# A change to a kernel

A Trainium2 kernel in raw Bass. Each change is traced through the code before it is run; then its result is given, and at the end why.

## The inputs

From the reference program:

~~~python
D_MODEL = 1024
BATCH = 1
SEQ = 512
DEPTH = 2
HEAD_DIM = 64
MLA_HEADS = 6
MLA_NOPE = 64
MLA_ROPE = 32
MLA_V = 64
MLA_Q_LORA = 256
MLA_KV_LORA = 128
NSA_HEADS = 6
NSA_KV_HEADS = 2
NSA_GROUP = NSA_HEADS // NSA_KV_HEADS
NSA_BRANCHES = 3
CMP_LEN = 32
CMP_STRIDE = 16
CMP_HIDDEN = 128
SEL_LEN = 64
SEL_TOPK = 16
WINDOW = 512
SB_HEADS = 4
D_MIX = MLA_HEADS * MLA_V + NSA_HEADS * HEAD_DIM + SB_HEADS * HEAD_DIM
D_FF = 2816
ROPE_THETA = 500000.0
PARTIAL_ROT = HEAD_DIM // 4
Q_BLOCK = 128
EPS = 1e-6
NEG_INF = -1e30
FORCE_SCORE = 1e4
NSA_KV_W = NSA_KV_HEADS * HEAD_DIM
IN_WIDTHS = (MLA_Q_LORA, MLA_KV_LORA, MLA_ROPE,
             NSA_HEADS * HEAD_DIM,
             NSA_KV_W, NSA_KV_W, NSA_KV_W, NSA_KV_W, NSA_KV_W, NSA_KV_W,
             NSA_HEADS * NSA_BRANCHES,
             SB_HEADS * HEAD_DIM, SB_HEADS * HEAD_DIM, SB_HEADS * HEAD_DIM)
D_IN = sum(IN_WIDTHS)
DEPTH_2 = 1
CHUNK = 128
GM_GROUPS = 8
GM_GROUP_DIM = 64
WINDOW_2 = 128
Q_HEADS = 8
def setup_inputs(seed=0):
    out = dict(first_inputs(seed))
    for name, value in second_inputs(seed + 1).items():
        if name != "x":
            out[name + "_2"] = value
    return out
def setup_inputs(seed=0):
    import zlib
    import numpy as np
    out = dict(_drawn_inputs(seed))
    spreads = {}
    factors = {'mla_q_norm': 5.514,
     'mla_kv_norm': 4.479,
     'nsa_gate_bias': 4.326,
     'nsa_cmp_pos_k': 8.0,
     'ffn2_norm': 2.926,
     'attn_norm_g_2': 3.288,
     'gm_v_norm_g_2': 6.896,
     'gm_b_spatial_2': 6.128,
     'attn_sinks_2': 61.112,
     'ffn_norm_g_2': 2.679,
     'router_group_b_2': 3.308,
     'router_expert_b_2': 32.913}
    for name, (base, spread) in spreads.items():
        noise = np.random.default_rng([zlib.crc32(name.encode()), seed]).standard_normal(out[name].shape)
        drawn = base * np.exp(spread * noise) if base else spread * noise
        out[name] = __import__('jax').numpy.asarray(drawn.astype(out[name].dtype))
    for name, factor in factors.items():
        out[name] = (out[name] * factor).astype(out[name].dtype)
    return out
~~~

## The kernel

This version passes the check below. Parts that the changes do not touch are left out, as marked.

~~~python
from contextlib import ExitStack
import numpy as np
import concourse.bass as bass
from concourse import mybir
ALU = mybir.AluOpType
ACT = mybir.ActivationFunctionType
AX = mybir.AxisListType
F32 = mybir.dt.float32
P = 128
S = 512
D = 1024
KC = D // P
TB = S // P
# ... lines 14 to 17 left out
FS = 256
GC = 0.7978845608028654
HD = 64
C_CQ, C_CKV, C_KR, C_NQ, C_KC, C_VC, C_KS, C_VS, C_KW, C_VW, C_G, C_SQ, C_SK, C_SV, C_END = (
    int(v) for v in np.cumsum([0, 256, 128, 32, 384, 128, 128, 128, 128, 128, 128, 18, 256, 256, 256]))
_CONST = {}
_CN = 0
for _name, _n in (("ident", 128), ("ones", 128), ("negones", 128), ("negtri", 128), ("causal", 128),
# ... lines 26 to 32 stand in the diff
    t = np.zeros((P, _CN), np.float32)
    def put(name, a):
        a = np.asarray(a, np.float32)
        t[:a.shape[0], _CONST[name][0]:_CONST[name][0] + a.shape[1]] = a
    r = np.arange(P)
# ... lines 38 to 65 left out
    put("desc4", np.tile(4.0 - np.arange(4), (P, 1)))
    put("desc16", np.tile(16.0 - np.arange(16), (P, 1)))
# ... lines 68 to 73 left out
    nf = np.maximum(dist, 1).astype(np.float32)
    large = 16 + (np.log(nf / np.float32(16)) / np.float32(np.log(8.0)) * np.float32(16)).astype(np.int32)
    bucket = np.where(dist < 16, dist, np.minimum(large, 31))
    rows = np.zeros((32, 384), np.float32)
    for j in range(384):
# ... lines 79 to 84 stand in the diff
    [("cq", 0, 0, "act"), ("cq", 1, 0, "act"), ("ckv", 0, 1, "act"), ("kr", 0, 1, "act")]
    + [("nq", 0, 2, "act"), ("nq", 1, 2, "act"), ("nq", 2, 3, "act"), ("kc", 0, 3, "act")]
    + [("vc", 0, 4, "act"), ("ks", 0, 4, "act"), ("vs", 0, 5, "act"), ("kw", 0, 5, "act")]
# ... lines 88 to 105 left out
NSL = D_FF // FS
# ... lines 107 to 121 left out
UNITS = []
# ... lines 123 to 125 left out
        for _b in br:
            UNITS.append((_kind, _h, _i, _b, _b == br[0], _b == br[-1]))
NU = len(UNITS)
# ... lines 129 to 135 stand in the diff
        up_step(i * 2 + 1, 1)
        down_step(i * 2, 0, False)
        up_step(i * 2 + 2, 0)
# ... lines 139 to 143 left out
def build(nc, a, out):
    with ExitStack() as ctx:
        def sb(name, shape):
            return ctx.enter_context(nc.sbuf_tensor(name, shape, F32))
        def sem(name):
            return ctx.enter_context(nc.semaphore(name))
        const = sb("const", [P, _CN])
        def cst(name, rows=P, lo=0, hi=None):
            c0, c1 = _CONST[name]
            return const[0:rows, c0 + lo:(c1 if hi is None else c0 + hi)]
        ident = cst("ident")
        x_T = sb("x_T", [P, KC, S])
        h_T = sb("h_T", [P, KC, S])
        o_T = sb("o_T", [P, KC, S])
        slot = [sb(f"weights{s}", [P, 2048]) for s in range(3)]
        hid = sb("hid", [P, 4, S])
        et = sb("exp_tile", [P, 2, S])
        rt = sb("recip_tile", [P, S])
        lora = sb("lora", [P, 4, S])
        rstd = sb("rstd", [P, S])
        arena = sb("arena", [P, 18000])
        probs = sb("probs", [P, 3, S])
        probs_T = sb("probs_T", [P, 2, S])
# ... lines 167 to 180 left out
        sinks = sb("sinks", [P, 8])
        rel = sb("rel", [32, 8])
        bs = sb("bs", [8, P])
        rw = sb("rw", [P, KC, 20])
        rb = sb("rb", [P, 20])
# ... lines 186 to 192 stand in the diff
            n = int(np.prod(dims))
            v = arena[:, off[0]:off[0] + n]
# ... lines 195 to 207 left out
        sv = view(TB, 256)
# ... lines 209 to 217 left out
        sig_b = o_T
        bias_t = view(8, 256)
        gv = view(S)
        ab_T = view(8, S)
        assert off[0] <= 18000, off[0]
# ... lines 223 to 229 stand in the diff
        sb_bank = [score[0:3], [score[3], turn[0], turn[1]]]
        sb_a = [lora, probs]
        sb_e = q6
        def sb_cols(t, j, lo, hi):
            b, o = SB_PLACE[j]
# ... lines 235 to 241 stand in the diff
        small_loaded = sem("small_loaded")
        acc_full = sem("acc_full")
        acc_free = [sem(f"acc_free{i}") for i in range(2)]
        x_final = sem("x_final")
        squared = sem("squared")
# ... lines 247 to 250 left out
        gu_full = sem("gu_full")
        sig_ready = sem("sig_ready")
        hid_done = sem("hid_done")
# ... lines 254 to 289 left out
        rel_stored = sem("rel_stored")
        bias_loaded = sem("bias_loaded")
# ... lines 292 to 299 stand in the diff
            return l * per_layer + n
        B1, BM, B2 = 0, T_FF, T_FF + T_MIX
        F1, FM, F2 = 0, T_FF, T_FF + T_MIX - NHD
        TG = 4 * NSL
        def full_at(l, base, n):
            return at(l, TLF, base + n + 1)
        def mix_full(l, n):
            return full_at(l, FM, n if n <= T_LIN else n - NHD)
        def free_at(l, base, n):
            return at(l, TL // 2, base // 2 + n // 2 + 1)
        def gu_at(l, base, n):
            return at(l, TG, base + n + 1)
# ... lines 312 to 324 left out
        x_gate = a["expert_w_gate_2"].rearrange("a e (c p) f -> (a e) p c f", p=P)
        x_up = a["expert_w_up_2"].rearrange("a e (c p) f -> (a e) p c f", p=P)
        x_down = a["expert_w_down_2"].rearrange("a e (c p) f -> (a e) p c f", p=P)
        def s3(s, c, n):
            return slot[s][:, 0:c * n].rearrange("p (c n) -> p c n", n=n)
        SECOND = ([("u", 0), ("u", 256), ("v", 0), ("v", 256), ("q", 0), ("q", 256), ("kv", 0)]
# ... lines 331 to 333 left out
        SEC_DMAS = [4 if n == "q" else 1 for n, _ in SECOND]
        NSEC = len(SECOND)
        SEC_T = ([("u", c, c // 2) for c in range(4)]
# ... lines 337 to 339 left out
                 + [("wst", b, None) for b in range(2)]
                 + [("sv", c, None) for c in range(4)]
                 + [("swa", h, None) for h in range(8)]
# ... lines 343 to 349 stand in the diff
        LAST2 = {ld: j for j, (_, _, ld) in enumerate(SEC_T) if ld is not None}
# ... lines 351 to 357 stand in the diff
            sp.dma_start(const[:, :], a["const"]).then_inc(params_loaded, 16)
            sp.dma_start(x_in, x_tok).then_inc(x_loaded, 16)
            with nc.allow_non_contiguous_dma(reason="small parameter vectors, once"):
                for i, name in enumerate(("ffn1_norm", "mix_norm", "ffn2_norm")):
# ... lines 362 to 375 left out
                sp.dma_start(gbias[:, :, :],
                             a["nsa_gate_bias"].partition_broadcast(P)).then_inc(params_loaded, 16)
                sp.dma_start(sinks[:, :],
                             a["attn_sinks_2"][0].partition_broadcast(P)).then_inc(params_loaded, 16)
                sp.dma_start(rel[:, :], a["rel_bias_2"]).then_inc(params_loaded, 16)
                sp.dma_start(bs[:, :], a["gm_b_spatial_2"][0]).then_inc(params_loaded, 16)
                sp.dma_start(rb[:, 0:4], a["router_group_b_2"][0].partition_broadcast(P)).then_inc(params_loaded, 16)
                sp.dma_start(rb[:, 4:20], a["router_expert_b_2"][0].rearrange("g e -> (g e)")
                             .partition_broadcast(P)).then_inc(params_loaded, 16)
# ... lines 385 to 390 left out
            def ffn(l, ph):
                gub, fb = ph * 2 * NSL, (F1, F2)[ph]
# ... lines 393 to 472 left out
            sp.wait_ge(x_final, KC * 3 * DEPTH)
            sp.dma_start(ws_n, a["gm_w_spatial_2"][0].rearrange("g t s -> t g s")).then_inc(ws_loaded, 16)
            sp.dma_start(gv, a["gm_v_norm_g_2"][0].partition_broadcast(P)).then_inc(ws_loaded, 16)
            for n, (name, c0) in enumerate(SECOND):
                s = n % 3
                if n < 2:
                    sp.wait_ge(gu_full, gu_at(L, 0, 0))
                elif n == 2:
                    sp.wait_ge(acc_full, full_at(L, 0, 0))
                else:
                    sp.wait_ge(acc_full, full_at(L, 0, full2(LAST2[n - 3] + 1)))
                if name == "q":
                    for c in range(2):
                        for g in range(2):
                            h = c0 // 128 + c + 4 * g
                            sp.dma_start(s3(s, KC, 256)[:, :, 128 * c + 64 * g:128 * c + 64 * g + 64],
                                         w_in2[:, :, 1024 + HD * h:1024 + HD * h + HD]).then_inc(w_loaded[s], 16)
                elif name in ("pa", "pb"):
                    sp.dma_start(s3(s, 4, 512), (w_pa if name == "pa" else w_pb)[:, :, c0:c0 + 512]
                                 ).then_inc(w_loaded[s], 16)
                elif name == "wo":
                    sp.dma_start(s3(s, KC, 256), w_out2[:, :, c0:c0 + 256]).then_inc(w_loaded[s], 16)
                else:
                    first = {"u": 0, "v": 512, "kv": 1536, "gate": 1792}[name]
                    sp.dma_start(s3(s, KC, 256), w_in2[:, :, first + c0:first + c0 + 256]
                                 ).then_inc(w_loaded[s], 16)
                if n == 6:
                    sp.wait_ge(relrow_ready, 1)
                    sp.dma_start(rel_dram, rrow.unsqueeze(1).broadcast_to([8, P, 384])).then_inc(rel_stored, 16)
# ... lines 502 to 536 stand in the diff
            sp.wait_ge(y_stored, 16 * TB)
        N_PARAMS = 16 * (1 + 3 * DEPTH + 4 + 2 * DEPTH + 11)
        L = DEPTH
        OUT_HEADS = [("mla", h) for h in range(6)] + [("nsa", h) for h in range(6)]
        ROPES = ([(q6[0:96, h, :], "mla", ("uq", h)) for h in range(6)]
# ... lines 542 to 561 left out
        def taken(eng, l, base, n):
            eng.wait_ge(acc_free[n % 2], free_at(l, base, n + 2))
        def unit_info(n):
            kind, h, i, br, first, last = UNITS[n]
# ... lines 566 to 598 left out
        def _(pe):
            mm = nc.tensor.matmul
            def acc_wait(l, base, n):
                pe.wait_ge(acc_free[n % 2], free_at(l, base, n))
                return acc[n % 2]
            def slot_wait(s, l, n_dmas):
                pe.wait_ge(w_loaded[s], at(l, 16 * SLOT_DMAS[s], 16 * n_dmas))
            def norm(k):
                pe.wait_ge(summed, k + 1)
# ... lines 608 to 614 stand in the diff
                        for w in range(2):
                            if c == 0:
                                slot_wait(w, l, dma_base[w] + sl + 1)
                            for kc in range(KC):
                                if isinstance(sl, int) and sl + c + w == 0:
                                    pe.wait_ge(h_ready, k * KC + kc + 1)
                                m = mm(score[2 * w + c][:, :], s3(w, KC, FS)[:, kc, c * P:(c + 1) * P],
                                       h_T[:, kc, :], start=kc == 0, stop=kc == KC - 1)
                        m.then_inc(gu_full, 1)
                def down(sl, par, last):
                    slot_wait(2, l, dma_base[2] + sl + 1)
                    pe.wait_ge(hid_done, at(l, TG, gub + sl * 2 + 4))
                    for c in range(KC):
                        pe.wait_ge(acc_free[c % 2], at(l, TL // 2, free_base // 2 + sl * (KC // 2) + c // 2 + 1))
                        for j in range(2):
                            m = mm(acc[c % 2][:, :], s3(2, 2, D)[:, j, c * P:(c + 1) * P],
                                   hid[:, 2 * par + j, :], start=j == 0, stop=j == 1)
                        m.then_inc(acc_full, 1)
                run_slices(pe, n, up, down)
# ... lines 634 to 684 left out
            def mix(l):
                for n, (name, i, ld, who) in enumerate(MIX):
# ... lines 687 to 738 left out
                    elif name == "rope":
                        t, kind, _ = ROPES[i]
# ... lines 741 to 751 left out
                    elif name in ("xs_k", "xs_v"):
                        src = nk[:, 0 if name == "xs_k" else 3, :]
                        pick = cst("ident", lo=i * HD, hi=(i + 1) * HD)
# ... lines 755 to 789 left out
                def sb_values(h):
                    r = slice((h % 2) * HD, (h % 2) * HD + HD)
                    ps = acc_wait(l, BM, T_LIN + NHD + h)
# ... lines 793 to 796 left out
                    m.then_inc(acc_full, 1)
# ... lines 798 to 807 left out
                for c in range(KC):
                    ld = W_OUT0 + c // 2
                    slot_wait(ld % 3, l, NSL + sum(MIX_DMAS[ld % 3:ld + 1:3]))
                    ps = acc_wait(l, BM, T_HEAD + c)
                    linear(ps, ld % 3, 256, (c % 2) * P, P, o_T, KC).then_inc(acc_full, 1)
            pe.sem_inc(acc_free[0], 1)
            pe.sem_inc(acc_free[1], 1)
# ... lines 815 to 820 stand in the diff
                if c >= 2:
                    pe.wait_ge(x_final, c - 1)
                for b in range(TB):
                    m = nc.tensor.transpose(turn[c % 2][:, b * P:(b + 1) * P], x_in[:, b, c * P:(c + 1) * P], ident)
                m.then_inc(xt_full, 1)
            pe.wait_ge(x_final, KC)
# ... lines 827 to 838 left out
            for n, (name, i, ld) in enumerate(SEC_T):
                if ld is not None:
                    s = ld % 3
                    slot_wait(s, L, sum(SEC_DMAS[s:ld + 1:3]))
# ... lines 843 to 854 left out
                if (name, i) == ("pa", 0):
                    taken(pe, L, 0, T2["swa", 6])
                    taken(pe, L, 0, T2["swa", 7])
                if (name, i) == ("wo", 0):
                    pe.wait_ge(merged_ready, KC)
# ... lines 860 to 867 stand in the diff
                elif name == "v":
                    m = by_token(ps, s, 256, 0, 256, (2 * (i % 2), 2 * (i % 2) + 1))
                elif name == "k":
                    m = linear(ps, s, 256, 0, P, h_T, KC)
# ... lines 872 to 884 left out
                elif name in ("pa", "pb"):
                    m = linear(ps, s, 512, (i % 4) * P, P, ab_T if name == "pa" else ab_T[:, 4:8, :], 4)
                elif name == "wo":
                    m = linear(ps, s, 256, (i % 2) * P, P, sig_a, KC)
                elif name == "route":
                    for b in range(TB):
# ... lines 891 to 901 stand in the diff
                if n >= 2:
                    pe.wait_ge(y_ready, n - 1)
                for c in range(4):
                    m = nc.tensor.transpose(turn[n % 2][:, c * P:(c + 1) * P],
# ... lines 906 to 908 left out
        def _(act):
            fn = nc.scalar.activation
            def norm(k):
                for c in range(KC):
                    act.wait_ge(x_final, k * KC + c + 1)
                    fn(h_T[:, c, :], x_T[:, c, :], ACT.Square).then_inc(squared, 1)
# ... lines 915 to 917 left out
                fn(rstd[:, :], rstd[:, :], ACT.Exp, scale=-0.5).then_inc(rstd_ready, 1)
            def slices(l, gub, n):
                def up(sl, par):
                    for c in range(2):
                        act.wait_ge(gu_full, gu_at(l, gub, sl * 2 + c + 1))
                        fn(et[:, c, :], score[c][:, :], ACT.Exp, scale=-1.0).then_inc(sig_ready, 1)
                run_slices(act, n, up, lambda *x: None)
            def attend(l, per, u0, n_units, info, fr, fbase, head0, dest, sink):
                def exps(n):
                    u = info(n)
                    w, st = u["w"], n % 4
                    act.wait_ge(max_ready, at(l, per, u0 + n + 1))
                    if n >= 3 and not sink:
                        act.wait_ge(t_full, at(l, per, u0 + n - 2))
# ... lines 932 to 1031 left out
            for n, (name, i, ld) in enumerate(SEC_T):
                if name in ("u", "v", "q", "k", "vtok", "gate"):
                    act.wait_ge(acc_full, full_at(L, 0, full2(n + 1)))
# ... lines 1035 to 1037 left out
                    elif name == "v":
                        b, hf = i % 2, i // 2
# ... lines 1040 to 1049 left out
                    m.then_inc(acc_free[n % 2], 1)
                if name == "gate" and i < 8:
                    act.wait_ge(gelu_pre, 2 * L + i + 1)
                    fn(probs[:, i % 2, :], probs[:, i % 2, :], ACT.Exp, scale=-2 * GC).then_inc(gelu_exp, 1)
                if name == "gate" and i == 10:
                    act.wait_ge(ln_pre, 1)
                    fn(lnst[:, 2, :], lnst[:, 1, :], ACT.Ln, scale=1.0 / 512, bias=eps[:, :])
                    act.drain()
                    fn(lnst[:, 3, :], lnst[:, 2, :], ACT.Exp, scale=-0.5).then_inc(ln_rstd, 1)
                if (name, i) == ("swa", 0):
# ... lines 1060 to 1070 stand in the diff
                fn(y_out[:, n // 2, (n % 2) * S:(n % 2 + 1) * S], turn[n % 2][:, :], ACT.Copy).then_inc(y_ready, 1)
        @block.vector
        def _(dve):
            V = nc.vector
            def norm(k, dest=h_T):
                dve.wait_ge(rstd_ready, k + 1)
                for c in range(KC):
                    V.scalar_tensor_tensor(dest[:, c, :], x_T[:, c, :], gains[:, bass.ds(k, 1), c:c + 1][:, 0, :],
                                           rstd[:, :], ALU.mult, ALU.mult).then_inc(h_ready, 1)
                    if dest is x_T:
                        dve.drain().then_inc(x_final, 1)
                        square_sum(k + 1, c - 1)
            def square_sum(k, c):
                if 1 <= c < KC - 1:
                    dve.wait_ge(squared, k * KC + c + 1)
# ... lines 1086 to 1092 stand in the diff
                        V.tensor_scalar(et[:, c, :], et[:, c, :], 1.0, None, ALU.add)
                        dve.drain()
                        V.reciprocal(rt[:, :], et[:, c, :])
# ... lines 1096 to 1106 stand in the diff
                    for c in range(KC):
                        dve.wait_ge(acc_full, full_at(l, base, sl * KC + c + 1))
                        V.scalar_tensor_tensor(x_T[:, c, :], acc[c % 2][:, :], coef, x_T[:, c, :],
                                               ALU.mult, ALU.add).then_inc(acc_free[c % 2], 1)
                        if last:
                            dve.drain().then_inc(x_final, 1)
                            square_sum(k, c - 1)
                def step(sl, par):
                    up(sl, par, (0,))
                    down(sl - 1, 1 - par, False)
                    up(sl, par, (1,))
                up(0, 0)
                with dve.Fori(0, (n - 1) // 2) as i:
                    step(i * 2 + 1, 1)
                    step(i * 2 + 2, 0)
                if n % 2 == 0:
                    step(n - 1, 1)
                down(n - 1, (n - 1) % 2, True)
            def attend(l, per, u0, n_units, info, sink):
                def maxima(n):
# ... lines 1127 to 1129 left out
                    dve.wait_ge(s_full, at(l, per, u0 + n + 1))
                    if sink:
                        if n >= 3:
                            dve.wait_ge(t_full, at(l, per, u0 + n - 2))
# ... lines 1134 to 1179 left out
            def mix(l):
                for n, (name, i, ld, who) in enumerate(MIX):
# ... lines 1182 to 1202 left out
                    elif name == "rope":
                        t, kind, _ = ROPES[i]
# ... lines 1205 to 1271 left out
            def route(n, ps):
                V.tensor_tensor(lg[:, :, :], ps[:, 0:80].rearrange("p (b g) -> p b g", g=20),
                                rb[:, :].unsqueeze(1).broadcast_to([P, TB, 20]), ALU.add
                                ).then_inc(acc_free[n % 2], 1)
# ... lines 1276 to 1286 left out
                first_max(rx[:, 5, :, :], 2, rx[:, 6, :, :], "desc16", 16, 3, rx[:, 7, :, :])
                V.tensor_scalar(rx[:, 8, :, :], rx[:, 7, :, :], NEG, None, ALU.mult)
                dve.drain()
# ... lines 1290 to 1295 stand in the diff
                V.tensor_reduce(rx[:, 12, :, 6:7], rx[:, 1, :, 0:4], AX.X, ALU.add)
                dve.wait_ge(route_exp, 2)
                V.tensor_scalar(rx[:, 12, :, 7:8], rx[:, 11, :, 0:1], 1.0, None, ALU.add)
# ... lines 1299 to 1308 left out
                V.tensor_tensor(comb[:, :, :], rx[:, 6, :, :], rx[:, 8, :, :], ALU.add).then_inc(comb_done, 1)
            V.memset(eps[:, :], EPS).then_inc(eps_ready, 1)
            dve.wait_ge(params_loaded, N_PARAMS)
            for c in range(KC):
                dve.wait_ge(xt_full, c + 1)
                V.tensor_copy(x_T[:, c, :], turn[c % 2][:, :]).then_inc(x_final, 1)
# ... lines 1315 to 1326 left out
            V.tensor_tensor(rrow, turn[0][0:8, 0:384], cst("window_row", rows=8), ALU.add).then_inc(relrow_ready, 1)
# ... lines 1328 to 1358 left out
            for b in range(TB):
                m = V.scalar_tensor_tensor(vtok[:, b, :], vtok[:, b, :], lnst[:, 3, b:b + 1], gv, ALU.mult, ALU.mult)
# ... lines 1361 to 1367 stand in the diff
                    t = (sig_a if i < 8 else sig_b)[:, i % 8, :]
                    V.tensor_scalar(t, t, 1.0, None, ALU.add)
                    dve.drain()
                    V.reciprocal(t, t)
                elif name == "wst":
                    V.tensor_tensor(ws_T[:, 4 * i:4 * i + 4, :], ps[:, :].rearrange("p (g t) -> p g t", t=P),
                                    cst("tril").unsqueeze(1).broadcast_to([P, 4, P]), ALU.mult
                                    ).then_inc(acc_free[n % 2], 1)
                elif name == "sv":
                    V.tensor_tensor(ab_T[:, i, :], ps[:, :], u_T[:, i, :], ALU.mult).then_inc(acc_free[n % 2], 1)
# ... lines 1378 to 1380 left out
                elif name == "pa":
                    V.tensor_tensor(sig_a[:, i, :], ps[:, :], sig_a[:, i, :], ALU.mult).then_inc(acc_free[n % 2], 1)
                elif name == "pb":
                    dve.drain()
                    V.tensor_tensor(rt[:, :], ps[:, :], sig_b[:, i, :], ALU.mult).then_inc(acc_free[n % 2], 1)
                    dve.drain()
                    V.tensor_tensor(sig_a[:, i, :], sig_a[:, i, :], rt[:, :], ALU.add).then_inc(merged_ready, 1)
                elif name == "wo":
                    V.tensor_tensor(x_T[:, i, :], ps[:, :], x_T[:, i, :], ALU.add).then_inc(acc_free[n % 2], 1)
                    dve.drain().then_inc(x_final, 1)
                    square_sum(3 * L + 2, i - 1)
                    if i == KC - 1:
# ... lines 1393 to 1401 stand in the diff
    from concourse.bass_utils import run_bass_kernel_spmd as run
    nc = bacc.Bacc("TRN2", target_bir_lowering=False, num_devices=1)
# ... lines 1404 to 1413 left out
~~~

## The check

Each version is built for the chip and then run in the instruction-level simulator with its race detector on. The run must end, and the outputs must be finite and agree with the reference within bounds. A version can fail by a data race, a semaphore race, a deadlock, NaN or inf, wrong values, a read of memory that it has not written, or a refusal by the build. The simulator fills memory that was never written with NaN and refuses most reads of bytes that still belong to an earlier tile.

## Change 1, to the kernel above

~~~diff
--- before.py
+++ after.py
@@ -26,7 +26,7 @@
                   ("strict", 128), ("tril", 128), ("r_mla", 96), ("r_nsa", 128), ("cos_mla", 512),
                   ("sin_mla", 512), ("cos_nsa", 512), ("sin_nsa", 512), ("cmp_mask", 4 * 31),
                   ("cmp_valid", 4), ("desc4", 4), ("desc16", 16), ("group_rows", 4 * 128),
-                  ("bucket_rows", 384), ("window_row", 384)):
+                  ("bucket_rows", 384), ("window_row", 384), ("iota", 512), ("slot_number", 4)):
     _CONST[_name] = (_CN, _CN + _n)
     _CN += _n
 def constant_table():
@@ -79,6 +79,8 @@
         if ok[j]:
             rows[bucket[j], j] = 1.0
     put("bucket_rows", rows)
+    put("iota", np.tile(np.arange(S), (P, 1)))
+    put("slot_number", r[:, None] + P * np.arange(S // P)[None, :])
     put("window_row", np.tile(np.where(ok, 0.0, NEG), (8, 1)))
     return t
 MIX = (
@@ -129,7 +131,7 @@
 NSA_HALF = lambda h: (h // 3, h % 3)
 SWA_UNITS = [(h, i) for h in range(8) for i in range(TB)]
 NX = 16
-MOE_SLICES = NX * 2
+XF = 512
 def run_slices(eng, n, up_step, down_step):
     up_step(0, 0)
     with eng.Fori(0, (n - 1) // 2) as i:
@@ -186,7 +188,10 @@
         lg = sb("lg", [P, TB, 20])
         rx = sb("rx", [P, 14, TB, 16])
         comb = sb("comb", [P, TB, 16])
-        comb_T = sb("comb_T", [16, S])
+        member = sb("member", [P, TB, 16])
+        rank = sb("rank", [P, TB, 16])
+        passes = sb("passes", [P, 2])
+        n_passes = ctx.enter_context(nc.sbuf_tensor("n_passes", [P, 1], mybir.dt.int32))
         eps = sb("eps", [P, 1])
         off = [0]
         def view(*dims):
@@ -223,7 +228,18 @@
         ws_T = lora[:, 0:2, :].rearrange("p a (b c) -> p (a b) c", c=P)
         ws_n = lora[:, 2:4, :].rearrange("p a (b c) -> p (a b) c", c=P)
         rrow = rt[0:8, 0:384]
-        cb = probs_T
+        big = [arena[:, k * 4096:(k + 1) * 4096].rearrange("p (c f) -> p c f", f=XF) for k in range(4)]
+        xg_w, xu_w = [big[0], big[2]], [big[1], big[3]]
+        xd = ([t[:, :].rearrange("p (c d) -> p c d", d=D) for t in slot]
+              + [h_T[:, 0:4, :].rearrange("p a b -> p (a b)").rearrange("p (c d) -> p c d", d=D)])
+        xd_w = [xd[0:2], xd[2:4]]
+        h_tok = o_T[:, :, :].rearrange("p a b -> p (a b)").rearrange("p (b d) -> p b d", d=D)
+        mine_T = [h_T[:, 4 + 2 * q:6 + 2 * q, :].rearrange("p a (c t) -> p (a c) t", t=P) for q in range(2)]
+        pick = [lora[:, q, :].rearrange("p (b t) -> p b t", t=P) for q in range(2)]
+        place = [lora[:, 2 + q, :] for q in range(2)]
+        rows = [probs_T[:, :, :], arena[:, 16384:16384 + 2 * S].rearrange("p (a t) -> p a t", t=S)]
+        rows_T = hid[0:16, 2:4, :]
+        xhid, xhid_T, y_slot = hid[:, 0, :], hid[:, 1, :], hid[:, 2:4, :]
         acc = [ctx.enter_context(nc.psum_tensor(f"acc{i}", [P, S], F32)) for i in range(2)]
         score = [ctx.enter_context(nc.psum_tensor(f"score{i}", [P, S], F32)) for i in range(4)]
         turn = [ctx.enter_context(nc.psum_tensor(f"turn{i}", [P, S], F32)) for i in range(2)]
@@ -235,7 +251,7 @@
             return t[:, b, o + lo:o + hi]
         SB_BANKS = ((0, S), (1, S), (2, 2 * P))
         rel_dram = nc.dram_tensor("rel_scratch", [8, P, 384], F32, kind="Internal").ap()
-        comb_dram = nc.dram_tensor("comb_scratch", [16, S], F32, kind="Internal").ap()
+        rows_dram = nc.dram_tensor("rows_scratch", [16, 2, S], F32, kind="Internal").ap()
         params_loaded = sem("params_loaded")
         x_loaded = sem("x_loaded")
         w_loaded = [sem(f"w_loaded{s}") for s in range(3)]
@@ -292,8 +308,29 @@
         merged_ready = sem("merged_ready")
         route_pre = sem("route_pre")
         route_exp = sem("route_exp")
-        comb_stored = sem("comb_stored")
-        cb_loaded = [sem(f"cb_loaded{i}") for i in range(2)]
+        rows_stored = sem("rows_stored")
+        member_ready = sem("member_ready")
+        rank_ready = sem("rank_ready")
+        passes_ready = sem("passes_ready")
+        htok_full = sem("htok_full")
+        htok_ready = sem("htok_ready")
+        xgate_loaded = [sem(f"xgate_loaded{i}") for i in range(2)]
+        xup_loaded = [sem(f"xup_loaded{i}") for i in range(2)]
+        xdown_loaded = [sem(f"xdown_loaded{i}") for i in range(2)]
+        rows_loaded = [sem(f"rows_loaded{i}") for i in range(2)]
+        pick_ready = sem("pick_ready")
+        gathered = sem("gathered")
+        mine_ready = sem("mine_ready")
+        xgu_full = sem("xgu_full")
+        xsig_ready = sem("xsig_ready")
+        xhid_ready = sem("xhid_ready")
+        xhid_turned = sem("xhid_turned")
+        xhidt_ready = sem("xhidt_ready")
+        xdown_full = sem("xdown_full")
+        yslot_ready = sem("yslot_ready")
+        place_ready = sem("place_ready")
+        scattered = sem("scattered")
+        scatter_taken = sem("scatter_taken")
         y_ready = sem("y_ready")
         y_stored = sem("y_stored")
         def at(l, per_layer, n):
@@ -343,7 +380,7 @@
                  + [("pa", c, 15 + c // 4) for c in range(8)]
                  + [("pb", c, 17 + c // 4) for c in range(8)]
                  + [("wo", c, 19 + c // 2) for c in range(8)]
-                 + [("route", 0, None), ("combt", 0, None)])
+                 + [("route", 0, None), ("rank", 0, None), ("combt", 0, None), ("rankt", 0, None)])
         NT2 = len(SEC_T)
         assert NT2 % 2 == 0 and NSEC % 3 == 2
         T2 = {(n, i): j for j, (n, i, _) in enumerate(SEC_T)}
@@ -351,7 +388,6 @@
         SWA0 = T2["swa", 0]
         def full2(n):
             return n - max(0, min(n - SWA0, 8))
-        BMOE, FMOE = NT2, NT2 - 8
         block = ctx.enter_context(nc.Block())
         @block.sync
         def _(sp):
@@ -502,35 +538,41 @@
                     sp.wait_ge(rel_stored, 16)
                     sp.dma_start(bias_t, bass.AP(rel_dram.tensor, 127, [[383, P], [384 * P, 8], [1, 256]])
                                  ).then_inc(bias_loaded, 16)
-            sp.wait_ge(acc_free[T2["combt", 0] % 2], free_at(L, 0, T2["combt", 0] + 2))
-            sp.dma_start(comb_dram, comb_T[:, :]).then_inc(comb_stored, 16)
-            sp.wait_ge(comb_stored, 16)
-            def x_ups(e, half, sl):
-                par = half
-                for s, w in ((0, x_gate), (1, x_up)):
-                    if not isinstance(sl, int) or sl > 0:
-                        sp.wait_ge(gu_full, gu_at(L, 0, sl * 2))
-                    else:
-                        sp.wait_ge(acc_full, full_at(L, 0, full2(LAST2[NSEC - 2 + s] + 1)))
-                    sp.dma_start(s3(s, KC, FS), w[e][:, :, half * FS:(half + 1) * FS]).then_inc(w_loaded[s], 16)
-                if not isinstance(sl, int) or sl > 1:
-                    sp.wait_ge(hid_done, L * TG + 2 + sl * 2 - 2)
-                sp.dma_start(cb[:, par, :], comb_dram[bass.ds(e, 1), :][0].partition_broadcast(P)).then_inc(cb_loaded[par], 16)
-            def x_downs(e, half, sl):
-                if not isinstance(sl, int) or sl > 0:
-                    sp.wait_ge(acc_full, full_at(L, FMOE, sl * KC))
-                else:
-                    sp.wait_ge(acc_full, full_at(L, 0, full2(LAST2[NSEC - 3] + 1)))
-                sp.dma_start(s3(2, 2, D), x_down[e][:, 2 * half:2 * half + 2, :]).then_inc(w_loaded[2], 16)
-            x_ups(0, 0, 0)
-            x_ups(0, 1, 1)
-            x_downs(0, 0, 0)
-            with sp.Fori(0, NX - 1) as i:
-                x_ups(i + 1, 0, i * 2 + 2)
-                x_downs(i, 1, i * 2 + 1)
-                x_ups(i + 1, 1, i * 2 + 3)
-                x_downs(i + 1, 0, i * 2 + 2)
-            x_downs(NX - 1, 1, MOE_SLICES - 1)
+            sp.wait_ge(acc_full, full_at(L, 0, full2(T2["wo", KC - 1] + 1)))
+            def x_weights(e, n, q):
+                sp.wait_ge(xgu_full, n + 1)
+                sp.dma_start(xg_w[q], x_gate[e]).then_inc(xgate_loaded[q], 16)
+                sp.dma_start(xu_w[q], x_up[e]).then_inc(xup_loaded[q], 16)
+            def x_rest(e, n, q):
+                sp.wait_ge(xdown_full, n + 1)
+                for t in range(2):
+                    sp.dma_start(xd_w[q][t], x_down[e][:, 2 * t:2 * t + 2, :]).then_inc(xdown_loaded[q], 16)
+                sp.wait_ge(place_ready, n + 1)
+                sp.dma_start(rows[q],
+                             rows_dram[bass.ds(e, 1)][0].partition_broadcast(P)).then_inc(rows_loaded[q], 16)
+            x_weights(0, 0, 0)
+            for q in range(2):
+                n = T2["combt" if q == 0 else "rankt", 0]
+                sp.wait_ge(acc_free[n % 2], free_at(L, 0, n + 2))
+            sp.dma_start(rows_dram, rows_T).then_inc(rows_stored, 16)
+            sp.wait_ge(rows_stored, 16)
+            sp.wait_ge(htok_ready, 2 * TB)
+            sp.wait_ge(passes_ready, 1)
+            n_p = sp.value_load(n_passes[0:1, 0:1], min_val=1, max_val=TB)
+            x_rest(0, 0, 0)
+            x_weights(1, 1, 1)
+            x_rest(1, 1, 1)
+            with sp.Fori(2, NX // 2 + 1) as i:
+                for q in range(2):
+                    x_weights(i * 2 + (q - 2), i * 2 + (q - 2), q)
+                    x_rest(i * 2 + (q - 2), i * 2 + (q - 2), q)
+            with sp.If(n_p > 1):
+                with sp.Fori(1, n_p) as ps_:
+                    with sp.Fori(1, NX // 2 + 1) as i:
+                        n = sp.snap(ps_ * NX + i * 2)
+                        for q in range(2):
+                            x_weights(i * 2 + (q - 2), n + (q - 2), q)
+                            x_rest(i * 2 + (q - 2), n + (q - 2), q)
             for b in range(TB):
                 sp.wait_ge(y_ready, 2 * b + 2)
                 sp.dma_start(y_tok[:, b, :], y_out[:, b, :]).then_inc(y_stored, 16)
@@ -608,7 +650,7 @@
                 mm(turn[0][:, :], cst("ones"), h_T[:, 0, :], start=True, stop=False)
                 pe.wait_ge(squared, k * KC + KC)
                 mm(turn[0][:, :], cst("ones"), h_T[:, KC - 1, :], start=False, stop=True).then_inc(ssq_full, 1)
-            def slices(l, base, free_base, gub, dma_base, n, k, per=1):
+            def slices(l, base, free_base, gub, dma_base, n, k):
                 def up(sl, par):
                     for c in range(2):
                         pe.wait_ge(hid_done, at(l, TG, gub + sl * 2 + c + 1))
@@ -815,6 +857,11 @@
             pe.sem_inc(acc_full, 1)
             pe.sem_inc(gu_full, 1)
             pe.sem_inc(hid_done, 2)
+            pe.sem_inc(mine_ready, 1)
+            pe.sem_inc(xgu_full, 2)
+            pe.sem_inc(xdown_full, 2)
+            pe.sem_inc(place_ready, 2)
+            pe.sem_inc(scatter_taken, 2)
             pe.wait_ge(params_loaded, N_PARAMS)
             pe.wait_ge(x_loaded, 16)
             for c in range(KC):
@@ -860,8 +907,20 @@
                 if name == "route":
                     norm(3 * L + 2)
                     pe.wait_ge(h_ready, KC * (3 * L + 3))
+                if name == "rank":
+                    for j in range(2 * TB):
+                        b, hf = j // 2, j % 2
+                        if j >= 2:
+                            pe.wait_ge(htok_ready, j - 1)
+                        for c in range(4):
+                            m = nc.tensor.transpose(turn[j % 2][:, c * P:(c + 1) * P],
+                                                    h_T[:, 4 * hf + c, b * P:(b + 1) * P], ident)
+                        m.then_inc(htok_full, 1)
+                    pe.wait_ge(member_ready, 1)
                 if name == "combt":
                     pe.wait_ge(comb_done, 1)
+                if name == "rankt":
+                    pe.wait_ge(rank_ready, 1)
                 ps = acc_wait(L, 0, n)
                 if name in ("u", "q", "gate"):
                     m = linear(ps, s, 256, (i % 2) * P, P, h_T, KC, KC * (3 * L + 1) if n == 0 else None)
@@ -891,11 +950,76 @@
                         for kc in range(KC):
                             m = mm(ps[:, b * 20:(b + 1) * 20], h_T[:, kc, b * P:(b + 1) * P], rw[:, kc, :],
                                    start=kc == 0, stop=kc == KC - 1)
-                elif name == "combt":
+                elif name == "rank":
                     for b in range(TB):
-                        m = nc.tensor.transpose(ps[0:16, b * P:(b + 1) * P], comb[:, b, :], ident)
+                        for j in range(b + 1):
+                            mm(ps[:, b * 16:(b + 1) * 16], cst("strict" if j == b else "ones"), member[:, j, :],
+                               start=j == 0, stop=j == b)
+                    for b in range(TB):
+                        m = mm(ps[:, 64:80], cst("ones"), member[:, b, :], start=b == 0, stop=b == TB - 1)
+                elif name in ("combt", "rankt"):
+                    for b in range(TB):
+                        m = nc.tensor.transpose(ps[0:16, b * P:(b + 1) * P],
+                                                (comb if name == "combt" else rank)[:, b, :], ident)
                 m.then_inc(acc_full, 1)
-            slices(L, FMOE, BMOE, 0, [sum(SEC_DMAS[s::3]) for s in range(3)], MOE_SLICES, 3 * L + 2)
+            def gather(pair, q):
+                pe.wait_ge(pick_ready, pair * 2 + q + 1)
+                pe.wait_ge(mine_ready, pair * 2 + q + 1)
+                for c in range(KC):
+                    for b in range(TB):
+                        m = mm(turn[c // 4][:, (c % 4) * P:(c % 4 + 1) * P], h_tok[:, b, c * P:(c + 1) * P],
+                               pick[q][:, b, :], start=b == 0, stop=b == TB - 1)
+                m.then_inc(gathered, 1)
+            def gate_up(pair, q):
+                pe.wait_ge(mine_ready, pair * 2 + q + 2)
+                for w, (wt, sem_) in enumerate(((xg_w, xgate_loaded), (xu_w, xup_loaded))):
+                    pe.wait_ge(sem_[q], pair * 16 + 16)
+                    for c in range(KC):
+                        m = mm(score[w][:, :], mine_T[q][:, c, :], wt[q][:, c, :], start=c == 0, stop=c == KC - 1)
+                m.then_inc(xgu_full, 1)
+            def turn_hidden(pair, q):
+                pe.wait_ge(xhid_ready, pair * 2 + q + 1)
+                for c in range(4):
+                    m = nc.tensor.transpose(score[0][:, c * P:(c + 1) * P], xhid[:, c * P:(c + 1) * P], ident)
+                m.then_inc(xhid_turned, 1)
+            def down_x(pair, q):
+                pe.wait_ge(xhidt_ready, pair * 2 + q + 1)
+                pe.wait_ge(xdown_loaded[q], pair * 32 + 32)
+                for hf in range(2):
+                    for c in range(4):
+                        m = mm(score[2 + hf][:, :], xhid_T[:, c * P:(c + 1) * P],
+                               xd_w[q][c // 2][:, c % 2, hf * S:(hf + 1) * S], start=c == 0, stop=c == 3)
+                m.then_inc(xdown_full, 1)
+            def scatter(pair, q):
+                pe.wait_ge(yslot_ready, pair * 2 + q + 1)
+                pe.wait_ge(place_ready, pair * 2 + q + 3)
+                for c in range(KC):
+                    pe.wait_ge(scatter_taken, pair * 16 + 8 * q + c + 1)
+                    mm(acc[c % 2][:, :], y_slot[:, c // 4, (c % 4) * P:(c % 4 + 1) * P], place[q],
+                       start=True, stop=True).then_inc(scattered, 1)
+            def step(pair, q, first=False, last=False):
+                gate_up(pair, q)
+                if not last:
+                    gather(pair + q, 1 - q)
+                turn_hidden(pair, q)
+                if not first:
+                    scatter(pair - 1 + q, 1 - q)
+                down_x(pair, q)
+            acc_wait(L, 0, NT2)
+            acc_wait(L, 0, NT2 + 1)
+            pe.wait_ge(htok_ready, 2 * TB)
+            pe.wait_ge(passes_ready, 1)
+            n_p = pe.value_load(n_passes[0:1, 0:1], min_val=1, max_val=TB)
+            with pe.Fori(0, n_p) as ps_:
+                pair0 = pe.snap(ps_ * (NX // 2))
+                gather(pair0, 0)
+                step(pair0, 0, first=True)
+                with pe.Fori(0, NX // 2 - 1) as i:
+                    pair = pe.snap(pair0 + i)
+                    step(pair, 1)
+                    step(pair + 1, 0)
+                step(pair0 + (NX // 2 - 1), 1, last=True)
+                scatter(pair0 + (NX // 2 - 1), 1)
             norm(3 * L + 3)
             pe.wait_ge(h_ready, KC * (3 * L + 4))
             for n in range(2 * TB):
@@ -1060,11 +1184,41 @@
                     attend(L, NU, 0, NSW, swa_info, L, 0, SWA0, ab_T[:, 4:8, :], True)
                 if name == "route":
                     norm(3 * L + 2)
+                    for j in range(2 * TB):
+                        act.wait_ge(htok_full, j + 1)
+                        fn(h_tok[:, j // 2, (j % 2) * S:(j % 2 + 1) * S], turn[j % 2][:, :], ACT.Copy
+                           ).then_inc(htok_ready, 1)
                     act.wait_ge(route_pre, 1)
                     fn(rx[:, 1, :, 0:4], rx[:, 0, :, 0:4], ACT.Exp).then_inc(route_exp, 1)
                     act.wait_ge(route_pre, 2)
                     fn(rx[:, 11, :, 0:1], rx[:, 10, :, 0:1], ACT.Exp).then_inc(route_exp, 1)
-            slices(L, 0, MOE_SLICES)
+            def mine_out(pair, q):
+                act.wait_ge(gathered, pair * 2 + q + 1)
+                for t in range(2):
+                    m = fn(mine_T[q][:, 4 * t:4 * t + 4, :], turn[t][:, :].rearrange("p (c t) -> p c t", t=P), ACT.Copy)
+                m.then_inc(mine_ready, 1)
+            def step(pair, q, last=False):
+                act.wait_ge(xgu_full, pair * 2 + q + 3)
+                fn(et[:, 0, :], score[0][:, :], ACT.Exp, scale=-1.0).then_inc(xsig_ready, 1)
+                if not last:
+                    mine_out(pair + q, 1 - q)
+                act.wait_ge(xhid_turned, pair * 2 + q + 1)
+                fn(xhid_T, score[0][:, :], ACT.Copy).then_inc(xhidt_ready, 1)
+                act.wait_ge(xdown_full, pair * 2 + q + 3)
+                for t in range(2):
+                    m = fn(y_slot[:, t, :], score[2 + t][:, :], ACT.Copy)
+                m.then_inc(yslot_ready, 1)
+            act.wait_ge(passes_ready, 1)
+            n_p = act.value_load(n_passes[0:1, 0:1], min_val=1, max_val=TB)
+            with act.Fori(0, n_p) as ps_:
+                pair0 = act.snap(ps_ * (NX // 2))
+                mine_out(pair0, 0)
+                step(pair0, 0)
+                with act.Fori(0, NX // 2 - 1) as i:
+                    pair = act.snap(pair0 + i)
+                    step(pair, 1)
+                    step(pair + 1, 0)
+                step(pair0 + (NX // 2 - 1), 1, last=True)
             norm(3 * L + 3)
             for n in range(2 * TB):
                 act.wait_ge(yt_full, n + 1)
@@ -1086,7 +1240,7 @@
                     m = V.tensor_tensor(h_T[:, 0, :], h_T[:, 0, :], h_T[:, c, :], ALU.add)
                     if c == KC - 2:
                         m.then_inc(summed, 1)
-            def slices(l, base, gub, n, coef, k, experts=False):
+            def slices(l, base, gub, n, coef, k):
                 def up(sl, par, chunks=(0, 1)):
                     for c in chunks:
                         dve.wait_ge(sig_ready, at(l, TG, gub + sl * 2 + c + 1))
@@ -1096,11 +1250,6 @@
                         dve.drain()
                         V.tensor_tensor(rt[:, :], rt[:, :], score[c][:, :], ALU.mult)
                         dve.drain()
-                        if experts:
-                            if c == 0:
-                                dve.wait_ge(cb_loaded[par], sl * 8 + (16 - 8 * par))
-                            V.tensor_tensor(rt[:, :], rt[:, :], cb[:, par, :], ALU.mult)
-                            dve.drain()
                         V.tensor_tensor(hid[:, 2 * par + c, :], rt[:, :], score[2 + c][:, :], ALU.mult
                                         ).then_inc(hid_done, 1)
                 def down(sl, par, last):
@@ -1290,6 +1439,7 @@
                 V.tensor_tensor(rx[:, 8, :, :], rx[:, 8, :, :], rx[:, 5, :, :], ALU.add)
                 dve.drain()
                 first_max(rx[:, 8, :, :], 4, rx[:, 6, :, :], "desc16", 16, 5, rx[:, 9, :, :])
+                V.tensor_tensor(member[:, :, :], rx[:, 7, :, :], rx[:, 9, :, :], ALU.add).then_inc(member_ready, 1)
                 V.tensor_tensor(rx[:, 10, :, 0:1], rx[:, 12, :, 4:5], rx[:, 12, :, 2:3], ALU.subtract
                                 ).then_inc(route_pre, 1)
                 dve.wait_ge(route_exp, 1)
@@ -1361,7 +1511,7 @@
             m.then_inc(vn_ready, 1)
             for n, (name, i, ld) in enumerate(SEC_T):
                 ps = acc[n % 2]
-                if name in ("wst", "sv", "pa", "pb", "wo", "route", "combt"):
+                if name in ("wst", "sv", "pa", "pb", "wo", "route", "rank", "combt", "rankt"):
                     dve.wait_ge(acc_full, full_at(L, 0, full2(n + 1)))
                 if name == "gate":
                     taken(dve, L, 0, n)
@@ -1393,9 +1543,64 @@
                         norm(3 * L + 2)
                 elif name == "route":
                     route(n, ps)
-                elif name == "combt":
-                    V.tensor_copy(comb_T[:, :], ps[0:16, :]).then_inc(acc_free[n % 2], 1)
-            slices(L, FMOE, 0, MOE_SLICES, 1.0, 3 * L + 3, experts=True)
+                elif name == "rank":
+                    V.tensor_scalar(rank[:, :, :], member[:, :, :], -4.0 * S, 4.0 * S, ALU.mult, ALU.add)
+                    V.tensor_reduce(passes[:, 0:1], ps[:, 64:80], AX.X, ALU.max)
+                    dve.drain()
+                    V.tensor_tensor(rank[:, :, :], rank[:, :, :], ps[:, 0:64].rearrange("p (b e) -> p b e", e=16),
+                                    ALU.add).then_inc(acc_free[n % 2], 1)
+                    dve.drain().then_inc(rank_ready, 1)
+                    V.tensor_scalar(passes[:, 1:2], passes[:, 0:1], float(P), 1.0, ALU.is_gt, ALU.add)
+                    for j in range(2, TB):
+                        dve.drain()
+                        V.scalar_tensor_tensor(passes[:, 1:2], passes[:, 0:1], float(j * P), passes[:, 1:2],
+                                               ALU.is_gt, ALU.add)
+                    dve.drain()
+                    V.tensor_copy(n_passes[:, :], passes[:, 1:2]).then_inc(passes_ready, 1)
+                elif name in ("combt", "rankt"):
+                    V.tensor_copy(rows_T[:, 0 if name == "combt" else 1, :], ps[0:16, :]).then_inc(acc_free[n % 2], 1)
+            def choose(e, p_, q):
+                V.tensor_tensor(pick[q], cst("iota").rearrange("p (a t) -> p a t", t=P)[:, bass.ds(p_, 1), :]
+                                .broadcast_to([P, TB, P]),
+                                rank[:, :, bass.ds(e, 1)].broadcast_to([P, TB, P]), ALU.is_equal
+                                ).then_inc(pick_ready, 1)
+            def take(pair, q):
+                for c in range(KC):
+                    dve.wait_ge(scattered, pair * 16 + 8 * q + c + 1)
+                    V.tensor_tensor(x_T[:, c, :], acc[c % 2][:, :], x_T[:, c, :], ALU.add
+                                    ).then_inc(scatter_taken, 1)
+            def step(pair, q, e, p_, first=False, last=False):
+                if not last:
+                    choose(e + 1, p_, 1 - q)
+                dve.wait_ge(xsig_ready, pair * 2 + q + 1)
+                V.tensor_scalar(et[:, 0, :], et[:, 0, :], 1.0, None, ALU.add)
+                dve.drain()
+                V.reciprocal(rt[:, :], et[:, 0, :])
+                dve.drain()
+                V.tensor_tensor(rt[:, :], rt[:, :], score[0][:, :], ALU.mult)
+                dve.drain()
+                V.tensor_tensor(xhid, rt[:, :], score[1][:, :], ALU.mult).then_inc(xhid_ready, 1)
+                dve.wait_ge(rows_loaded[q], pair * 16 + 16)
+                V.scalar_tensor_tensor(place[q], rows[q][:, 1, :], cst("slot_number")[:, bass.ds(p_, 1)],
+                                       rows[q][:, 0, :], ALU.is_equal, ALU.mult).then_inc(place_ready, 1)
+                if not first:
+                    take(pair - 1 + q, 1 - q)
+            dve.drain()
+            n_p = dve.value_load(n_passes[0:1, 0:1], min_val=1, max_val=TB)
+            with dve.Fori(0, n_p) as ps_:
+                pair0 = dve.snap(ps_ * (NX // 2))
+                choose(0, ps_, 0)
+                step(pair0, 0, 0, ps_, first=True)
+                with dve.Fori(0, NX // 2 - 1) as i:
+                    pair = dve.snap(pair0 + i)
+                    step(pair, 1, i * 2 + 1, ps_)
+                    step(pair + 1, 0, i * 2 + 2, ps_)
+                step(pair0 + (NX // 2 - 1), 1, NX - 1, ps_, last=True)
+                take(pair0 + (NX // 2 - 1), 1)
+            dve.drain().then_inc(x_final, KC)
+            for c in range(KC):
+                dve.drain()
+                square_sum(3 * L + 3, c)
             norm(3 * L + 3)
 def kernel(**inputs):
     import concourse.bacc as bacc
~~~

### Trace

1. The diff, hunk by hunk.
   - Constants gain `iota` (512) and `slot_number` (4). `MOE_SLICES` goes, `XF` comes.
   - `comb_T` (512 floats) goes; `member`, `rank`, `passes` and `n_passes` (int32) come.
   - Views: `big` over arena 0..16384, `rows[1]` at 16384..17408, `xd` over the slots and `h_T[:, 0:4]`, `mine_T` over `h_T[:, 4:8]`, `h_tok` over `o_T`, `pick`/`place` over `lora`, and `rows_T`, `xhid`, `xhid_T`, `y_slot` over `hid`.
   - DRAM scratch becomes [16,2,512]. Many semaphores are new. `SEC_T` gains `rank` and `rankt`.
   - SP: double-buffered expert loads and pass loops.
   - PE: credits, token transposes, rank matmuls, gather/gate_up/turn/down/scatter.
   - ACT: token copies, `mine_out`, exp, copies. DVE: `member`, `rank`, `passes`, `choose`, `take`, the final norm.

2. Space. Growth is 516+64+64+2+1-512 = 135 floats, 540 bytes a partition. The total cannot be formed because tile declarations are left out. The arena views end at 17408 of 18000, so they fit.

3. Rank arithmetic. A non-member starts at 4*512 = 2048 and a member at 0. The matmuls add earlier blocks through `ones` and the own block through `strict`, whose table lines are left out. If it is a strict 0/1 triangle, either direction gives each member a distinct slot. Columns 64:80 hold the counts. The groups share a bank, but each closes before the next opens; the Trainium skill says that `first_mm` clears bits, not data, so finished columns survive. `passes` is 1+(n>128)+(n>256)+(n>384), at most 4, and `iota` covers 4*128 slots.

4. Is `rx[:, 9]` complete when `member` reads it? `first_max(... rx[:, 7, :, :])` is followed directly by a reader of `rx[:, 7]` in the passing code. The body is left out, so that shows only consistency; the printed lines give no fault. The `rank` writer has a drain before its add and another before `rank_ready`. Each `passes` step has a drain.

5. Accumulator parity. Two names are added, so `NT2` stays even: route and combt use acc[0], rank and rankt acc[1]. Each has one PE `acc_full` and one DVE `acc_free`. In `rank` the `acc_free` increment sits on the second PSUM reader, with a drain after the first. `acc_wait(L, 0, NT2)` and `NT2 + 1` then cover both banks before scatter.

6. Are old bytes still in use when the first loads land? `x_weights(0,0,0)` waits for the last `wo` matmul, which follows `merged_ready` and every reader of `sig_a` and `ab_T`. `x_rest(1,1,1)` overwrites `h_T[:, 0:4]`; SP has by then waited for `htok_ready` 8, combt and rankt, so the router matmuls and transposes are done. `rows_T` shares `y_slot`'s bytes: ACT's first `y_slot` write waits `xdown_full` 3, behind `xdown_loaded`, which SP issues after `rows_stored` 16. This closes too.

7. SP counts. Credits are xgu_full 2, xdown_full 2, place_ready 2. Load n=2 waits `xgu_full` 3 (gate_up 0 done), `xdown_full` 3 (down 0 done) and `place_ready` 3 (place 0 made). The loop `Fori(2, 9)` gives experts 2..15; later passes use `Fori(1, 9)`, giving 0..15 and n from 16. Down weights are two DMAs on one semaphore, awaited together at `pair * 32 + 32`. The Trainium skill warns that DMAs in flight together on one semaphore make intermediate values meaningless; only the full sum is awaited, and the next pair starts after down_x.

8. Experts 0 and 1 on PE. `gather(0,0)` needs pick 1 and mine credit 1. `gate_up(0,0)` needs `mine_ready` 2 (ACT's copy 0). `gather(0,1)` needs pick 2 and mine 2, so both turn banks are emptied. `turn_hidden` waits `xhid_ready` 1, after ACT's exp and both DVE reads of score[0], score[1]. `down_x` waits `xhidt_ready` 1. In step 1, `scatter(0,0)` waits `yslot_ready` 1 and `place_ready` 3. Last step: `gate_up(pair0+7,1)` needs mine 17, and pass two's gather needs 17, which is 1+16.

9. Can scatter overwrite an acc bank being read? For flat index k the wait is k+1 with credit 2, so k-1 takes are done, including k-2, the same bank's last reader. DVE waits `scattered` k+1. This is exact at k=0, 64 and 127.

10. Reuse of the SBUF buffers.
   - `pick[1-q]` written in step e was read by gather e-1; DVE passed `xsig_ready` e-1, which follows gate_up e-1, issued later on PE. The skill says matmuls complete in program order.
   - `place[q]` was read by scatter e-2, taken in step e-1.
   - `y_slot` is rewritten after `xdown_full` e, and scatter e-1 precedes down_x e.
   - score[2:4] are rewritten after `xhidt_ready` e, which ACT issues behind its earlier copies. ACT is strict FIFO by the skill.

11. Is the last pair of takes a same-engine hazard on `x_T`? `step(..., last=True)` ends with take 14 and take 15 follows without a drain. Scatter 15, c=0 waits until take 14, c=6 has finished, and DVE waits on that scatter, so `x_T[:, 0, :]` has landed; c=1 waits through c=7. The suspicion is answered by `scatter_taken`.

12. Cycle check. PE scatter e-1 needs take e-2, and takes inside it need DVE past `rows_loaded` e; SP issues those after down_x e-2 and place e-2. ACT's `mine_out(e+1)` needs gather e+1, whose pick is made at DVE's step start. No step needs a later one.

13. Shapes and values. Gather gives [feature, slot], gate_up [slot, 512], the transposes [f, slot], down [slot, 1024] and scatter [d, token], matching `x_T`. Empty slots have zero rows, so exp(0)+1 = 2 and all is finite. `place` multiplies `comb` where rank equals slot + 128p. PSUM is touched only by PE, ACT and DVE, with fp32 writes.

14. Final norm. `dve.drain().then_inc(x_final, KC)` supplies the eight counts that `down(last)` gave. The quick reference says compute semaphores step by 1, yet `pe.sem_inc(hid_done, 2)` steps by 2 in the running code; the printed lines do not show a refusal of 8 on a drain. `square_sum` for c=1..6 waits `squared`, with a drain each time. ACT's squares reuse `h_T` only after every scatter.

15. Weighing. Nothing printed fails on any schedule. The riskiest new access is the reload of `h_T[:, 0:4]`, closed at first by `htok_ready` and later by `xdown_full`. Residual risks are the builder's handling of runtime bounds and the unseen `strict` table. The forecast is that it passes.

Verdict before the run: it passes the check (chance of passing: 79 in 100).

### Result

The version passed the check.

## Why change 1 passed

A near version failed with a data race:

~~~text
RaceCondition: Single-core race (core 0)
READ(h_T) without proper synchronization with prior op WRITE(h_T) which is DVE instruction #2412, but this READ is only synchronized with DVE instructions through #2411.
Prior Instruction I-9775 : DVE TensorTensor wait:S[squared]>=74 out=[dt.float32@h_T_set:[[4096, 128], [1, 512]]] in=[dt.float32@h_T_set:[[4096, 128], [1, 512]], dt.float32@h_T_set+512:[[4096, 128], [1, 512]]] op=AluOpType.add 
Current Instruction I-9777 : DVE TensorTensor wait:S[squared]>=75 out=[dt.float32@h_T_set:[[4096, 128], [1, 512]]] in=[dt.float32@h_T_set:[[4096, 128], [1, 512]], dt.float32@h_T_set+1024:[[4096, 128], [1, 512]]] op=AluOpType.add 
~~~

From that version to this one:

~~~diff
--- before.py
+++ after.py
@@ -1600,4 +1600,5 @@
             dve.drain().then_inc(x_final, KC)
             for c in range(KC):
+                dve.drain()
                 square_sum(3 * L + 3, c)
             norm(3 * L + 3)
~~~

The weakest point is the sum of squares after the expert passes. `square_sum` runs `V.tensor_tensor(h_T[:, 0, :], h_T[:, 0, :], h_T[:, c, :], ALU.add)` for c = 1 to 6, so each add after the first reads the tile that the previous add on the same engine wrote.

The unchanged `down` code in `slices` and the unchanged `wo` path put `dve.drain().then_inc(x_final, 1)` before each `square_sum` call. The new code raises `x_final` once, by `KC`, and thereby loses the per-call drain. The `dve.drain()` inside `for c in range(KC):` replaces it.

The near version differs only by that line. With 3L+3 = 9 and KC = 8, the adds for c = 1 and c = 2 wait for `squared` 74 and 75, the two waits in the message. I-9777 reads `h_T` after I-9775 wrote it, but is synchronized only through #2411, not #2412. The `squared` waits follow ACT's squares and do not order one DVE add after another.

The deciding rule is in the message. The Trainium skill's Vector engine page agrees: it says that the flush after each operation does not make a same-engine read-after-write safe, and its PSUM page says that an explicit drain waits until the engine is idle. How the near version behaves on a chip is not run.

The trace in hindsight. The forecast was right. Step 14 reached the deciding line, "with a drain each time", though it did not name the hazard on `h_T[:, 0, :]` from one add to the next; step 15 ranked the reload of `h_T[:, 0:4]` as riskiest instead.

Recounted: 135 floats, mine 17, and scatter 15 at c=0 waiting for 119 takes all agree with the code.

Step 3 rested on the unseen `strict` table and step 4 on the unseen `first_max` body. The pass settles, for the build and simulator only, the increment of 8 on a drain, the runtime loop bounds and those left-out lines on these inputs.

To carry over. When a change merges several drain-with-increment calls into one, check whether the drains also separated in-place Vector adds on one tile; a wait on another engine's semaphore orders those adds only where that engine's increment follows, through waits, the earlier one, as in step 11.
